# Layer 1's attention-gate modulation vector moved from PE matmuls in the input projection to the DVE accumulation in layer 0's FFN, with the DVE piece schedule respaced

A Trainium2 kernel in raw Bass, reviewed for correctness before it was run.

## The reference

~~~python
import jax, jax.numpy as jnp
from jax import lax
import numpy as np
D_MODEL = 2048
BATCH = 1
SEQ = 128
DEPTH = 2
DEC_BATCH = 1
DEC_SEQ = 128
PAST_LEN = 128
GRID_W = 64
HEAD_DIM = 128
H_A = 6
H_B = 6
KV_B = 2
REP_B = H_B // KV_B
G_C = 4
C_GROUP = 128
W_A = H_A * HEAD_DIM
W_B = H_B * HEAD_DIM
W_C = G_C * C_GROUP
MIX_WIDTH = W_A + W_B + W_C
NA_ROWS = 8
NA_COLS = 16
WIN = 128
BLK = 128
CHUNK = 128
D_FF = -(-8 * D_MODEL // (3 * 256)) * 256
N_MOD = 6
ROPE_BASE = 10000.0
NORM_EPS = 1e-6
ATTN_SCALE = HEAD_DIM ** -0.5
Q_A = 0
K_A = Q_A + W_A
V_A = K_A + W_A
Q_B = V_A + W_A
K_B = Q_B + W_B
V_B = K_B + KV_B * HEAD_DIM
U_C = V_B + KV_B * HEAD_DIM
V_C = U_C + W_C
IN_WIDTH = V_C + W_C
kernel_name = 'hybrid_prefix_diffusion_step'
def rms_norm(x, g):
    x32 = x.astype(jnp.float32)
    y = x32 * lax.rsqrt(jnp.mean(x32 * x32, axis=-1, keepdims=True) + NORM_EPS)
    return (y * g.astype(jnp.float32)).astype(x.dtype)
def layer_norm(x, g, b):
    x32 = x.astype(jnp.float32)
    mu = jnp.mean(x32, axis=-1, keepdims=True)
    xc = x32 - mu
    y = xc * lax.rsqrt(jnp.mean(xc * xc, axis=-1, keepdims=True) + NORM_EPS)
    return (y * g.astype(jnp.float32) + b.astype(jnp.float32)).astype(x.dtype)
def rope_1d(x, pos):
    half = x.shape[-1] // 2
    freqs = ROPE_BASE ** (-jnp.arange(half, dtype=jnp.float32) / half)
    ang = pos.astype(jnp.float32)[:, None] * freqs[None, :]
    cos, sin = jnp.cos(ang), jnp.sin(ang)
    x32 = x.astype(jnp.float32)
    x1, x2 = x32[..., :half], x32[..., half:]
    return jnp.concatenate([x1 * cos - x2 * sin, x1 * sin + x2 * cos], axis=-1).astype(x.dtype)
def axial_rope(x):
    n = x.shape[-2]
    t = jnp.arange(n)
    half = x.shape[-1] // 2
    return jnp.concatenate([rope_1d(x[..., :half], t // GRID_W),
                            rope_1d(x[..., half:], t % GRID_W)], axis=-1)
def modulation(cond, w_mod, b_mod):
    m = jax.nn.silu(cond) @ w_mod + b_mod
    return jnp.split(m[..., None, :], N_MOD, axis=-1)
def split_projection(h, w_in):
    z = h @ w_in
    b, L, _ = z.shape
    def heads(a, nh):
        return a.reshape(b, L, nh, HEAD_DIM).transpose(0, 2, 1, 3)
    q_a = heads(z[..., Q_A:K_A], H_A)
    k_a = heads(z[..., K_A:V_A], H_A)
    v_a = heads(z[..., V_A:Q_B], H_A)
    q_b = z[..., Q_B:K_B].reshape(b, L, KV_B, REP_B, HEAD_DIM).transpose(0, 2, 3, 1, 4)
    k_b = heads(z[..., K_B:V_B], KV_B)
    v_b = heads(z[..., V_B:U_C], KV_B)
    u_c = jax.nn.gelu(z[..., U_C:V_C])
    v_c = jax.nn.gelu(z[..., V_C:IN_WIDTH])
    return q_a, k_a, v_a, q_b, k_b, v_b, u_c, v_c
def merge_heads(o_a, o_b, o_c, w_out):
    b, _, L, _ = o_a.shape
    o_a = o_a.transpose(0, 2, 1, 3).reshape(b, L, W_A)
    o_b = o_b.transpose(0, 3, 1, 2, 4).reshape(b, L, W_B)
    return jnp.concatenate([o_a, o_b, o_c], axis=-1) @ w_out
def context_attention(q, k, v, sink):
    b, g, r, s, d = q.shape
    nq = s // BLK
    qb = jnp.moveaxis(q.reshape(b, g, r, nq, BLK, d), 3, 0)
    def block(qi):
        sc = jnp.einsum('bgrqd,bgkd->bgrqk', qi, k).astype(jnp.float32) * ATTN_SCALE
        if sink is not None:
            sk = jnp.broadcast_to(sink.astype(jnp.float32)[None, :, :, None, None], (b, g, r, BLK, 1))
            sc = jnp.concatenate([sc, sk], axis=-1)
        p = jax.nn.softmax(sc, axis=-1)[..., :s].astype(v.dtype)
        return jnp.einsum('bgrqk,bgkd->bgrqd', p, v)
    out = lax.map(block, qb)
    return jnp.moveaxis(out, 0, 3).reshape(b, g, r, s, d)
def neighbourhood_attention(q, k, v, ck, cv, rpb):
    b, h, n, d = q.shape
    rows = n // GRID_W
    kr = min(NA_ROWS, rows)
    r = jnp.arange(rows)
    row_idx = jnp.clip(r - kr // 2, 0, rows - kr)[:, None] + jnp.arange(kr)[None, :]
    col = jnp.arange(GRID_W)
    c0 = jnp.clip(col - NA_COLS // 2, 0, GRID_W - NA_COLS)
    col_ok = (col[None, :] >= c0[:, None]) & (col[None, :] < c0[:, None] + NA_COLS)
    idx_r = row_idx - r[:, None] + NA_ROWS - 1
    idx_c = jnp.clip(col[None, :] - col[:, None] + NA_COLS - 1, 0, 2 * NA_COLS - 2)
    bias = rpb[:, idx_r[:, None, :, None], idx_c[None, :, None, :]].astype(jnp.float32)
    q5 = q.reshape(b, h, rows, GRID_W, d)
    k_band = k.reshape(b, h, rows, GRID_W, d)[:, :, row_idx]
    v_band = v.reshape(b, h, rows, GRID_W, d)[:, :, row_idx]
    s_loc = jnp.einsum('bhrqd,bhrjkd->bhrqjk', q5, k_band).astype(jnp.float32) * ATTN_SCALE + bias[None]
    s_loc = jnp.where(col_ok[:, None, :], s_loc, -jnp.inf).reshape(b, h, rows, GRID_W, kr * GRID_W)
    s_ctx = jnp.einsum('bhrqd,bhsd->bhrqs', q5, ck).astype(jnp.float32) * ATTN_SCALE
    p = jax.nn.softmax(jnp.concatenate([s_loc, s_ctx], axis=-1), axis=-1).astype(v.dtype)
    p_loc = p[..., :kr * GRID_W].reshape(b, h, rows, GRID_W, kr, GRID_W)
    p_ctx = p[..., kr * GRID_W:]
    out = (jnp.einsum('bhrqjk,bhrjkd->bhrqd', p_loc, v_band)
           + jnp.einsum('bhrqs,bhsd->bhrqd', p_ctx, cv))
    return out.reshape(b, h, n, d)
def window_attention(q, k, v, ck, cv, sink):
    b, g, r, n, d = q.shape
    nb = n // BLK
    span = BLK + 2 * WIN
    pad = ((0, 0), (0, 0), (WIN, WIN), (0, 0))
    kp, vp = jnp.pad(k, pad), jnp.pad(v, pad)
    idx = (jnp.arange(nb) * BLK)[:, None] + jnp.arange(span)[None, :]
    kb, vb = kp[:, :, idx], vp[:, :, idx]
    qb = q.reshape(b, g, r, nb, BLK, d)
    qpos = jnp.arange(n).reshape(nb, BLK)
    kpos = idx - WIN
    ok = ((jnp.abs(qpos[:, :, None] - kpos[:, None, :]) <= WIN)
          & (kpos[:, None, :] >= 0) & (kpos[:, None, :] < n))
    s_loc = jnp.einsum('bgrnqd,bgnkd->bgrnqk', qb, kb).astype(jnp.float32) * ATTN_SCALE
    s_loc = jnp.where(ok, s_loc, -jnp.inf)
    s_ctx = jnp.einsum('bgrnqd,bgsd->bgrnqs', qb, ck).astype(jnp.float32) * ATTN_SCALE
    sk = jnp.broadcast_to(sink.astype(jnp.float32)[None, :, :, None, None, None], (b, g, r, nb, BLK, 1))
    p = jax.nn.softmax(jnp.concatenate([s_loc, s_ctx, sk], axis=-1), axis=-1).astype(v.dtype)
    sc = ck.shape[2]
    out = (jnp.einsum('bgrnqk,bgnkd->bgrnqd', p[..., :span], vb)
           + jnp.einsum('bgrnqs,bgsd->bgrnqd', p[..., span:span + sc], cv))
    return out.reshape(b, g, r, n, d)
def chunk_gmlp(u, v, w_s, b_s, ln_g, ln_b):
    b, L, _ = v.shape
    vn = layer_norm(v, ln_g, ln_b).reshape(b, L // CHUNK, CHUNK, G_C, C_GROUP)
    s = jnp.einsum('gpq,bnqgc->bnpgc', w_s, vn) + b_s.T[None, None, :, :, None]
    return u * s.reshape(b, L, W_C)
def ffn_sublayer(x, shift, scale, gate, g_pre, g_post, w_gate, w_up, w_down):
    h = rms_norm(x, g_pre) * (1 + scale) + shift
    f = (jax.nn.silu(h @ w_gate) * (h @ w_up)) @ w_down
    return x + gate * rms_norm(f, g_post)
def setup_inputs(seed: int = 0) -> dict:
    key = jax.random.key(seed)
    ks = jax.random.split(key, 26)
    def nrm(k, shape, s):
        return jax.random.normal(k, shape, jnp.float32) * s
    D = D_MODEL
    return {
        'x_prompt': nrm(ks[0], (BATCH, SEQ, D), 1.0),
        'x_sample': nrm(ks[1], (DEC_BATCH, DEC_SEQ, D), 1.0),
        'cache_a_k': nrm(ks[2], (DEC_BATCH, DEPTH, H_A, PAST_LEN, HEAD_DIM), 1.0),
        'cache_a_v': nrm(ks[3], (DEC_BATCH, DEPTH, H_A, PAST_LEN, HEAD_DIM), 1.0),
        'cache_b_k': nrm(ks[4], (DEC_BATCH, DEPTH, KV_B, PAST_LEN, HEAD_DIM), 1.0),
        'cache_b_v': nrm(ks[5], (DEC_BATCH, DEPTH, KV_B, PAST_LEN, HEAD_DIM), 1.0),
        'c': nrm(ks[6], (DEC_BATCH, D), 1.0),
        'c_ctx': nrm(ks[7], (D,), 1.0),
        'mod_w': nrm(ks[8], (DEPTH, D, N_MOD * D), 0.5 * D ** -0.5),
        'mod_b': nrm(ks[9], (DEPTH, N_MOD * D), 0.02),
        'norm_mix_pre': 1.0 + nrm(ks[10], (DEPTH, D), 0.05),
        'norm_mix_post': 1.0 + nrm(ks[11], (DEPTH, D), 0.05),
        'norm_ffn_pre': 1.0 + nrm(ks[12], (DEPTH, D), 0.05),
        'norm_ffn_post': 1.0 + nrm(ks[13], (DEPTH, D), 0.05),
        'w_in': nrm(ks[14], (DEPTH, D, IN_WIDTH), D ** -0.5),
        'w_out': nrm(ks[15], (DEPTH, MIX_WIDTH, D), MIX_WIDTH ** -0.5),
        'rpb_a': nrm(ks[16], (DEPTH, H_A, 2 * NA_ROWS - 1, 2 * NA_COLS - 1), 0.3),
        'sink_b': nrm(ks[17], (DEPTH, KV_B, REP_B), 1.0),
        'gmlp_ln_g': 1.0 + nrm(ks[18], (DEPTH, W_C), 0.05),
        'gmlp_ln_b': nrm(ks[19], (DEPTH, W_C), 0.02),
        'gmlp_w': nrm(ks[20], (DEPTH, G_C, CHUNK, CHUNK), CHUNK ** -0.5),
        'gmlp_b': 1.0 + nrm(ks[21], (DEPTH, G_C, CHUNK), 0.1),
        'w_gate': nrm(ks[22], (DEPTH, D, D_FF), D ** -0.5),
        'w_up': nrm(ks[23], (DEPTH, D, D_FF), D ** -0.5),
        'w_down': nrm(ks[24], (DEPTH, D_FF, D), D_FF ** -0.5),
    }
def reference(x_prompt, x_sample, cache_a_k, cache_a_v, cache_b_k, cache_b_v, c, c_ctx,
              mod_w, mod_b, norm_mix_pre, norm_mix_post, norm_ffn_pre, norm_ffn_post,
              w_in, w_out, rpb_a, sink_b, gmlp_ln_g, gmlp_ln_b, gmlp_w, gmlp_b,
              w_gate, w_up, w_down):
    xp = x_prompt
    ka_list, va_list, kb_list, vb_list = [], [], [], []
    for l in range(DEPTH):
        sm, cm, gm, sf, cf, gf = modulation(c_ctx, mod_w[l], mod_b[l])
        h = rms_norm(xp, norm_mix_pre[l]) * (1 + cm) + sm
        q_a, k_a, v_a, q_b, k_b, v_b, u_c, v_c = split_projection(h, w_in[l])
        o_a = context_attention(q_a[:, :, None], k_a, v_a, None)[:, :, 0]
        o_b = context_attention(q_b, k_b, v_b, sink_b[l])
        o_c = chunk_gmlp(u_c, v_c, gmlp_w[l], gmlp_b[l], gmlp_ln_g[l], gmlp_ln_b[l])
        xp = xp + gm * rms_norm(merge_heads(o_a, o_b, o_c, w_out[l]), norm_mix_post[l])
        xp = ffn_sublayer(xp, sf, cf, gf, norm_ffn_pre[l], norm_ffn_post[l], w_gate[l], w_up[l], w_down[l])
        ka_list.append(k_a)
        va_list.append(v_a)
        kb_list.append(k_b)
        vb_list.append(v_b)
    xs = x_sample
    for l in range(DEPTH):
        sm, cm, gm, sf, cf, gf = modulation(c, mod_w[l], mod_b[l])
        h = rms_norm(xs, norm_mix_pre[l]) * (1 + cm) + sm
        q_a, k_a, v_a, q_b, k_b, v_b, u_c, v_c = split_projection(h, w_in[l])
        o_a = neighbourhood_attention(q_a, k_a, v_a, cache_a_k[:, l], cache_a_v[:, l], rpb_a[l])
        o_b = window_attention(axial_rope(q_b), axial_rope(k_b), v_b,
                               cache_b_k[:, l], cache_b_v[:, l], sink_b[l])
        o_c = chunk_gmlp(u_c, v_c, gmlp_w[l], gmlp_b[l], gmlp_ln_g[l], gmlp_ln_b[l])
        xs = xs + gm * rms_norm(merge_heads(o_a, o_b, o_c, w_out[l]), norm_mix_post[l])
        xs = ffn_sublayer(xs, sf, cf, gf, norm_ffn_pre[l], norm_ffn_post[l], w_gate[l], w_up[l], w_down[l])
    new_a_k = jnp.stack(ka_list, axis=1)
    new_a_v = jnp.stack(va_list, axis=1)
    new_b_k = jnp.stack(kb_list, axis=1)
    new_b_v = jnp.stack(vb_list, axis=1)
    return (xp, xs, new_a_k, new_a_v, new_b_k, new_b_v)
_drawn_inputs = setup_inputs
def setup_inputs(seed=0):
    import zlib
    import numpy as np
    out = dict(_drawn_inputs(seed))
    spreads = {}
    factors = {'norm_mix_post': 2.707,
     'norm_ffn_post': 2.92,
     'rpb_a': 5.05,
     'sink_b': 8.0,
     'gmlp_ln_g': 4.256,
     'gmlp_ln_b': 8.0,
     'cache_b_k': 2.89}
    for name, (base, spread) in spreads.items():
        noise = np.random.default_rng([zlib.crc32(name.encode()), seed]).standard_normal(out[name].shape)
        drawn = base * np.exp(spread * noise) if base else spread * noise
        out[name] = __import__('jax').numpy.asarray(drawn.astype(out[name].dtype))
    for name, factor in factors.items():
        out[name] = (out[name] * factor).astype(out[name].dtype)
    return out
~~~

## The kernel before

This version passed the check below.

Parts that the change does not touch are left out, as marked.

~~~python
from contextlib import ExitStack
import numpy as np
import concourse.bass as bass
from concourse import mybir
F32 = mybir.dt.float32
F32R = mybir.dt.float32r
ALU = mybir.AluOpType
ACT = mybir.ActivationFunctionType
AX_X = mybir.AxisListType.X
P = 128
D = 2048
KD = D // P
DEPTH = 2
CH = 512
ND = D // CH
NH = 6
KVB = 2
GC = 4
W_IN = 4608
W_INC = W_IN // CH
Q_A, K_A, V_A, Q_B, K_B, V_B, U_C, V_C = 0, 768, 1536, 2304, 3072, 3328, 3584, 4096
FF = 5632
FFC = FF // CH
GROUPS = [(0, 4), (4, 4), (8, 3)]
NMODC = 6 * D // CH
SCALE = float(P) ** -0.5
EPS = 1e-6
NEG = -1e30
GRID = 64
KB = 2
UNIT = KD // KB
RING = 4
LEFT = 2
LEAD = 4
IN_ONE = {1: range(0, 4), 5: range(4, 8)}
IN_FIRST, IN_SECOND = {3: range(0, 4)}, {3: range(4, 8)}
LOAD_ONE = {0: [0], 1: [1], 2: [2], 3: [3], 4: [4], 5: [5], 6: [6], 7: [7]}
LOAD_FIRST, LOAD_SECOND = ({0: [j], 2: [j + 1], 4: [j + 2], 6: [j + 3]} for j in (0, 4))
MOD_INIT = 2 * ND
MOD_WIN = W_INC // 2
MOD_OUT = ND // 2
MOD_PE = [2, 3, 4, 8, 9, 10]
MOD_DVE = [5, 6, 7, 11]
MPIECES = 2 * KD
FFN_PIECE = [104, 472]
DVE_FIRST = {5: FFN_PIECE[0] + 8, 6: FFN_PIECE[0] + 92, 7: FFN_PIECE[0] + 176, 11: FFN_PIECE[1] + 8}
def dve_piece_at(v, i):
    return DVE_FIRST[v] + 5 * i // 2
def dve_reduce_at(v):
    return dve_piece_at(v, MPIECES - 1)
DVE_PIECES = {dve_piece_at(v, i): (v, i) for v in MOD_DVE for i in range(MPIECES)}
MOD_FETCH = {g - 3: e for g, e in DVE_PIECES.items()}
MOD_REDUCE = {dve_reduce_at(v): v for v in MOD_DVE}
MOD_TAIL = {dve_reduce_at(v) + 2: v for v in MOD_DVE}
MOD_ROW = {dve_reduce_at(v) + 5: v for v in MOD_DVE}
MOD_COLS = {dve_reduce_at(v) + 8: v for v in MOD_DVE}
def dve_op(v, i, s=0):
    return (MOD_DVE.index(v) * MPIECES + i) * 2 + s
def ring_piece(m=None, j=0, v=None, i=0):
    if v is None:
        return m * UNIT + j + MPIECES * sum(d < vector_of(m) for d in MOD_DVE)
    return MOD_INIT * UNIT + MPIECES * (v - 2) + i
def vector_of(m):
    return 0 if m < MOD_INIT else MOD_PE[(m - MOD_INIT) // ND]
GELU_BEFORE = [("turn_ck", 1), ("turn", 1, 1)]
BANKS = ["A0", "A1", "B0", "B1", "M", "X0", "X1", "T"]
def attention_steps():
    def mods(*parts):
        return [(f"mod_{p}",) for p in parts]
    s = mods("first") + [("turn", 0, b) for b in range(5)] + mods("second")
    s += [("score", 0), ("gate",), ("turn_ws",), ("turn_ck", 0), ("turn_ck", 1)] + mods("tail", "first")
    s += [("score", 1)] + [("turn", 1, b) for b in range(3)] + [("soft", 0)] + mods("second")
    s += [("norm_v", 0), ("turn", 1, 3), ("turn", 1, 4), ("value", 0), ("soft", 1)] + mods("tail", "first")
    s += [("score", 2), ("norm_v", 1)] + mods("second") + [("value", 1)] + mods("tail", "first")
    s += [("score", 3), ("soft", 2), ("gate_c", 0), ("gate_c", 1)] + mods("second")
    s += [("value", 2), ("soft", 3), ("turn_c", 0), ("turn_c", 1)] + mods("tail", "first")
    s += [("value", 3)] + mods("second", "tail")
    return s
def mod_ends(m):
# ... lines 80 to 84 left out
QUARTER = 2 * W_INC
# ... lines 86 to 88 left out
START_MOD = {QUARTER * n + r: (2 * n + 2 + i // 2, range(4 * (i % 2), 4 * (i % 2) + 4))
             for n in range(ND - 1) for i, r in enumerate((1, 4, 7, 10))}
START_MOD.update({QUARTER * 2 + 13: (MOD_INIT, range(0, 4)), QUARTER * 2 + 16: (MOD_INIT, range(4, 8))})
START_MOD.update({QUARTER * 3 + r: (MOD_INIT + 1 + i // 2, range(4 * (i % 2), 4 * (i % 2) + 4))
                  for i, r in enumerate((1, 4, 7, 10, 13, 16))})
START_FETCH = {g + 3 + h: (m, js[2 * h:2 * h + 2]) for g, (m, js) in START_MOD.items() for h in range(2)}
def start_chunk(m):
    return (m % 2) * ND + m // 2
def score_banks(n):
    return [range(0, 4), range(4, 6)] if n < 2 else [range(0, 2), range(2, 4), range(4, 6)]
class Plan:
    def __init__(self):
        self.unit, self.mod, self.use = 0, 0, dict.fromkeys(BANKS, 0)
        self.fills, self.fill = dict.fromkeys(BANKS, 0), {}
        self.at = {}
        self.turn_bank = 0
        self.acc_bank = 0
        self.mark(("init",))
        self.take("X0")
        self.mods(MOD_INIT)
        for l in range(DEPTH):
            self.pre(l, 0)
            self.mark((l, "win"))
            self.unit += W_INC
            self.mods(MOD_WIN)
            self.takes(["A0", "A1"], (W_INC + 1) // 2 if l else ND * W_INC // 2)
            self.takes(["B0", "B1"], W_INC // 2 if l else ND * W_INC // 2)
            self.mark((l, "att"))
            self.attention(l)
            self.mark((l, "out"))
            self.unit += ND
            self.takes(["A0", "A1", "B0", "B1"], ND // 2)
            self.mods(MOD_OUT + 1)
            self.pre(l, 1)
            for g, (_, n) in enumerate(GROUPS):
                self.mark((l, "up", g))
                self.unit += 2 * n
                self.takes(["A0", "A1", "B0", "B1", "X0", "X1"], n)
                if g == 1:
                    self.gate(l, 1)
                self.mark((l, "down", g))
                self.unit += n if n < 4 else ND
                self.takes(["A0", "A1", "B0", "B1"], ND // 2)
    def mark(self, key):
        self.at[key] = (self.unit, self.mod, dict(self.use))
    def mods(self, n):
        self.mod += n
        self.takes(["M", "T"], n)
# ... lines 137 to 157 left out
    def attention(self, l):
        uses = []
        for step in attention_steps():
# ... lines 161 to 172 left out
            elif step[0] == "mod_first":
                self.mods(1)
            uses.append((step, banks, mine if step[0] == "mod_first" else mine - 1))
        self.at[(l, "attention")] = uses
def build_program(nc, a):
    plan = Plan()
    TOTAL = plan.unit * UNIT
# ... lines 180 to 183 left out
    with ExitStack() as ctx:
        def sem(name):
            return ctx.enter_context(nc.semaphore(name))
        def sb(name, shape, dt=F32, at=ctx):
            return at.enter_context(nc.sbuf_tensor(name, shape, dt))
        bank = {b: ctx.enter_context(nc.psum_tensor(f"bank_{b}", [P, CH], F32)) for b in BANKS}
# ... lines 190 to 194 left out
        x = sb("x", [P, 2, D])
        xt_hi = sb("xt_hi", [P, KD, 2 * P], F32R)
        with ExitStack() as until_mix:
            gate_ffn = sb("gate_ffn", [P, 2, D], F32, until_mix)
        xt_lo = sb("xt_lo", [P, KD, 2 * P], F32R)
        ffn = ExitStack()
        with ExitStack() as until_ffn:
# ... lines 202 to 257 left out
        PADW = 2 * GRID - 1
        rpb_pad = nc.dram_tensor("rpb_pad", [DEPTH * NH * 3, PADW], F32, kind="Internal").ap()
        rpb_rows = nc.dram_tensor("rpb_rows", [GRID, DEPTH * NH * 3, PADW], F32, kind="Internal").ap()
        gate_rows = nc.dram_tensor("gate_rows", [DEPTH * 2, 2 * KD, P], F32, kind="Internal").ap()
# ... lines 262 to 323 left out
        def z_complete(engine, l):
            for b in ("A0", "A1", "B0", "B1"):
                engine.wait_ge(freed[b], plan.at[(l, "att")][2][b] + 1)
        def vec_count(l, which):
            return 2 * l + which + ND
        N_CONST = 13
        N_ATT = 12
        block = ctx.enter_context(nc.Block())
        @block.sync
        def _(sp):
            def mod_room(q):
                q -= RING
                if q < 0:
                    return
                for v in MOD_DVE:
                    i = q - ring_piece(v=v)
                    if 0 <= i < MPIECES:
                        return sp.wait_ge(acc_step, dve_op(v, i, 1) + 1)
                sp.wait_ge(mod_used, q - MPIECES * sum(ring_piece(v=v) <= q for v in MOD_DVE) + 1)
            def mod_piece(q, lv, k, n):
                src = a["mod_w"][lv, k * P:(k + 1) * P, n:n + KB * CH].rearrange("p (t n) -> p t n", n=CH)
# ... lines 345 to 354 left out
            def chunk(u, w, row0, col, pieces=UNIT, ph=0):
                for j in range(pieces):
                    piece(u, ph + j, w[row0 + j * KB * P:row0 + (j + 1) * KB * P, bass.ds(col, CH)])
            def mod_chunk(m, l, js=range(UNIT), col=None):
                for j in js:
                    q = ring_piece(m, j)
                    if m < MOD_INIT:
# ... lines 362 to 365 left out
                    else:
                        lv, v = divmod(vector_of(m), 6)
                        mod_piece(q, lv, ND * (m % ND) + j // 2, v * D + j % 2 * KB * CH)
            def both(u, w, col, m=0, l=0, behind={}, js=range(UNIT)):
                for j in js:
                    piece(u, j, w[j * KB * P:(j + 1) * KB * P, bass.ds(col, CH)])
                    if j in behind:
                        mod_chunk(m, l, behind[j])
            def first_unit(u, w, col):
                both(u, w, col, js=range(LEAD))
            def both_rest(u, w, col, m, l):
                for j in range(LEAD):
                    mod_chunk(m, l, LOAD_FIRST.get(j, []))
                both(u, w, col, m, l, LOAD_FIRST, range(LEAD, UNIT))
            def start_load(q):
                _, c, j = start_piece(q)
                piece(0, q, a["w_in"][0, j * KB * P:(j + 1) * KB * P, c * CH:(c + 1) * CH])
            for m in range(2):
                mod_chunk(m, 0, range(0, 4), start_chunk(m))
                if m == 0:
                    for q in range(LEAD):
                        start_load(q)
                mod_chunk(m, 0, range(4, 8), start_chunk(m))
            for q in range(LEAD, ND * QUARTER):
                start_load(q)
                if q in START_FETCH:
                    m, js = START_FETCH[q]
                    mod_chunk(m, 0, js, start_chunk(m))
            for q in range(ND * QUARTER, ND * QUARTER + LEAD + 1):
                if q in START_FETCH:
                    m, js = START_FETCH[q]
                    mod_chunk(m, 0, js)
            for l in range(DEPTH):
                if l:
                    u, m, _ = plan.at[(l, "win")]
                    w = a["w_in"][l]
                    both_rest(u, w, 0, m, l)
                    both(u + 1, w, CH, m, l, LOAD_SECOND)
                    for i in range(1, W_INC // 2):
                        both(i * 2 + u, w, i * 2 * CH, i + m, l, LOAD_FIRST)
                        both(i * 2 + (u + 1), w, i * 2 * CH + CH, i + m, l, LOAD_SECOND)
                    both(u + W_INC - 1, w, (W_INC - 1) * CH)
                u, m, _ = plan.at[(l, "out")]
                w = a["w_out"][l]
                first_unit(u, w, 0)
                for step, _, m_att in plan.at[(l, "attention")]:
                    if step[0] == "mod_first":
                        mod_chunk(m_att, l)
                both_rest(u, w, 0, m, l)
                both(u + 1, w, CH, m, l, LOAD_SECOND)
                for i in range(1, ND // 2):
                    both(i * 2 + u, w, i * 2 * CH, i + m, l, LOAD_FIRST)
                    both(i * 2 + (u + 1), w, i * 2 * CH + CH, i + m, l, LOAD_SECOND)
                first_unit(plan.at[(l, "up", 0)][0], a["w_gate"][l], 0)
                mod_chunk(m + MOD_OUT, l)
                for g, (c0, n) in enumerate(GROUPS):
                    u, _, _ = plan.at[(l, "up", g)]
                    both(u, a["w_gate"][l], c0 * CH, js=range(0 if g else LEAD, UNIT))
                    for i in range(0, n - 1):
                        chunk(i * 2 + (u + 1), a["w_up"][l], 0, i * CH + c0 * CH)
                        chunk(i * 2 + (u + 2), a["w_gate"][l], 0, i * CH + (c0 + 1) * CH)
                    chunk(u + 2 * n - 1, a["w_up"][l], 0, (c0 + n - 1) * CH)
                    u, m, _ = plan.at[(l, "down", g)]
# ... lines 429 to 434 left out
                if l + 1 < DEPTH:
                    first_unit(plan.at[(l + 1, "win")][0], a["w_in"][l + 1], 0)
            sp.wait_ge(kv_stored, 16 * 4 * DEPTH)
            for n in range(ND):
# ... lines 439 to 444 left out
        def _(pool):
# ... lines 446 to 487 left out
            for l in range(DEPTH):
                n_rstd += 1
                power(ms[:], rstd[:], ms_ready, n_rstd, rstd_ready)
                pool.wait_ge(xt_ready, xt_count(l, 0))
                pool.wait_ge(w_used, (plan.at[(l, "win")][0] + 4) * UNIT)
                load(ck[:, 0:NH, :], a["cache_a_k"][0, l].rearrange("h k d -> k h d"), att_loaded)
                load(ck[:, NH:, :], a["cache_b_k"][0, l].rearrange("h k d -> k h d"), att_loaded)
# ... lines 495 to 543 left out
        def _(pe):
            def free(b, i):
                pe.wait_ge(freed[b], i + 1)
            def read(b, i):
                pe.wait_ge(freed[b], i + 2)
            def dense(u, pair, i, hi, lo, nk=KD, ph=0, ready=None, m=None, behind={}):
                free(pair + "0", i)
                free(pair + "1", i)
# ... lines 552 to 563 left out
            def dve_vector(g):
                if g in MOD_REDUCE:
                    v = MOD_REDUCE[g]
                    pe.wait_ge(acc_step, dve_op(v, MPIECES))
                    for s in range(2):
                        for c in range(ND):
# ... lines 570 to 582 left out
            def start():
# ... lines 584 to 609 left out
                mod_tail(MOD_INIT + ND - 1)
            def mod(m, js=range(UNIT)):
                if m >= MOD_INIT:
                    return mod_quarter(m, js)
                for j in js:
                    mraw_ready(pe, ring_piece(m, j))
                    for kb in range(KB):
# ... lines 617 to 620 left out
                    mm.then_inc(mod_used, 1)
            def mod_quarter(m, js):
                for j in js[::2]:
                    for i in (j, j + 1):
                        mraw_ready(pe, ring_piece(m, i))
                    k = ND * (m % ND) + j // 2
                    for c in range(ND):
                        mm = pe.matmul(bank["M"][32 * c:32 * c + 32, :], cond[:, 2 * k:2 * k + 32],
                                       mraw[:, ring_piece(m, j + c // 2) % RING, c % 2, :], start=(k == 0), stop=(k == KD - 1))
                        if c % 2:
                            mm.then_inc(mod_used, 1)
            def mod_tail(m):
                if not mod_ends(m):
                    return
# ... lines 635 to 655 left out
            def pre(l, which):
                def ready(k):
                    if k in (1, 3):
                        turn_x(l, which, 2 + k // 2)
# ... lines 660 to 662 left out
                turn_x(l, which, 1)
                return ready
            def gates(l, which):
                pe.wait_ge(gate_ready, 2 * l + which + 1)
# ... lines 667 to 670 left out
            def attention(l):
                got = {}
                for step, banks, m in plan.at[(l, "attention")]:
                    kind = step[0]
                    if kind in ("mod_first", "mod_second"):
                        mod(m, range(UNIT // 2) if kind == "mod_first" else range(UNIT // 2, UNIT))
                    elif kind == "mod_tail":
                        mod_tail(m)
                    elif kind == "gate":
                        gates(l, 0)
# ... lines 681 to 735 left out
                        b, i = banks[0]
                        free(b, i)
                        for g in range(GC):
                            mm = pe.matmul(bank[b][:, g * P:(g + 1) * P], wst[:, g, :],
                                           z[:, s, V_C + g * P:V_C + (g + 1) * P], start=True, stop=True)
                        mm.then_inc(filled[b], 1)
                    elif kind == "turn_c":
                        s = step[1]
                        read(*got[("gate_c", s)][0])
                        turn(*banks[0], [z[:, s, U_C + g * P:U_C + (g + 1) * P] for g in range(GC)])
                    if banks:
                        got[step] = banks
                return got
            pe.wait_ge(const_loaded, 16 * N_CONST)
            pe.wait_ge(freed["X0"], 1)
            for t in range(4):
                mm = pe.transpose(bank["X0"][:, t * P:(t + 1) * P], vrows[:, t, :], ident[:])
            mm.then_inc(filled["X0"], 1)
            pe.wait_ge(cond_ready, 1)
            start()
            for l in range(DEPTH):
                u, m, use = plan.at[(l, "win")]
                def pair(i, ready=None):
                    dense(i * 2 + u, "A", i + use["A0"], xt_hi, xt_lo, ready=ready, m=i + m, behind=IN_FIRST)
                    dense(i * 2 + (u + 1), "B", i + use["B0"], xt_hi, xt_lo, m=i + m, behind=IN_SECOND)
                    mod_tail(i + m)
                if l:
                    pair(0, pre(l, 0))
                    for i in range(1, W_INC // 2):
                        pair(i)
                    dense(u + W_INC - 1, "A", use["A0"] + W_INC // 2, xt_hi, xt_lo)
                got = attention(l)
                u, m, use = plan.at[(l, "out")]
                for step, banks in got.items():
                    if step[0] in ("value", "turn_c"):
                        for b, i in banks[-2:]:
                            read(b, i)
                for i in range(0, ND // 2):
                    dense(i * 2 + u, "A", i + use["A0"], xt_hi, xt_lo, m=i + m, behind=IN_FIRST)
                    dense(i * 2 + (u + 1), "B", i + use["B0"], xt_hi, xt_lo, m=i + m, behind=IN_SECOND)
                    mod_tail(i + m)
                mod(m + MOD_OUT)
                mod_tail(m + MOD_OUT)
                ready = pre(l, 1)
                for g, (c0, n) in enumerate(GROUPS):
                    u, _, use = plan.at[(l, "up", g)]
                    def turn_hidden(i):
                        for s in range(2):
                            read(f"B{s}", i + use[f"B{s}"])
                            turn(f"X{s}", i + use[f"X{s}"], [hid[:, s, t * P:(t + 1) * P] for t in range(4)])
                    dense(u, "A", use["A0"], xt_hi, xt_lo, ready=None if g else ready)
                    for i in range(0, n - 1):
                        dense(i * 2 + (u + 1), "B", i + use["B0"], xt_hi, xt_lo)
                        dense(i * 2 + (u + 2), "A", i + (use["A0"] + 1), xt_hi, xt_lo)
                        turn_hidden(i)
                    dense(u + 2 * n - 1, "B", use["B0"] + n - 1, xt_hi, xt_lo)
                    def hidden_first(k):
                        if k == KB:
# ... lines 794 to 802 left out
                    for i in range(ND):
                        p = "AB"[i % 2]
                        dense(u, p, use2[p + "0"] + i // 2, ht_hi, ht_lo, nk=4 * n, ph=2 * n * i,
                              ready=hidden_ready if i else hidden_first)
        def ahead(split, u, ph=0, pieces=UNIT, between=None, leave=0):
            for j in range(pieces - leave):
                split(u, ph + LEAD + j)
                if between and j == pieces - 1 - max(leave, 1):
                    between()
        def left_over(split, u, ph=0, pieces=UNIT, part=None):
            for j in range(LEFT) if part is None else [part]:
                split(u, ph + LEAD + pieces - LEFT + j)
        def past_end(u, ph):
            return isinstance(u, int) and u * UNIT + ph >= TOTAL
        @block.scalar
        def _(act):
            n_sq = [0]
            n_hi = [0]
            def split(u, ph):
# ... lines 822 to 826 left out
                act.copy(whi[:, ph % RING], raw[:, ph % RING]).then_inc(hi_ready, 1)
                if u * UNIT + ph in MOD_ROW:
                    v = MOD_ROW[u * UNIT + ph]
                    act.wait_ge(acc_read, MOD_DVE.index(v) + 1)
                    row(vector_tail(v))
            def fill_of(b, i):
# ... lines 833 to 838 left out
            def high(dst, src):
                n_hi[0] += 1
                act.copy(dst, src).then_inc(hi_x, 1)
            def mod_row(i):
                if not mod_ends(i):
                    return
# ... lines 845 to 850 left out
            def squares(l, which, m=None):
                for n in range(ND):
                    if m and n == ND - 1:
                        mod_row(m)
                    for s in range(2):
                        if l or which:
                            act.wait_ge(x_new, 16 * l - 8 * (1 - which) + 2 * n + s + 1)
                        square(x[:, s, n * CH:(n + 1) * CH], ssx[:, s, n:n + 1])
            def pre_part(l, which, b):
# ... lines 860 to 869 left out
                for s, (bk, i) in enumerate(uses):
                    act.wait_ge(freed[bk], i + 2)
                    high(xt_hi[:, 4 * b:4 * b + 4, s * P:(s + 1) * P], xtmp[:, b % 2, s])
            def pre(l, which, m=None):
                squares(l, which, m)
# ... lines 875 to 877 left out
            def start():
                for m in range(2):
                    mod_row(m)
                act.wait_ge(vec_ready, 1)
                pre_part(0, 0, 0)
                for q in range(ND * QUARTER):
                    n, r = divmod(q, QUARTER)
                    split(0, q + LEAD)
                    if n + 1 < ND and r in (5, 11):
                        mod_row(2 * n + 2 + (r == 11))
                    if n + 1 < ND and r == 13:
                        act.wait_ge(vec_ready, n + 2)
                        pre_part(0, 0, n + 1)
                mod_row(MOD_INIT + ND - 1)
            def attention(l):
                z_complete(act, l)
                for step, banks, m in plan.at[(l, "attention")]:
                    kind = step[0]
                    if step in GELU_BEFORE:
                        s = GELU_BEFORE.index(step)
                        act.activation(z[:, s, U_C:W_IN], z[:, s, U_C:W_IN], ACT.Gelu_apprx_tanh).then_inc(gelu_ready, 1)
                    if kind == "mod_second":
                        mod_row(m)
                    elif kind in ("turn", "turn_ck", "turn_ws"):
                        b, i = banks[0]
# ... lines 903 to 923 left out
                    elif kind == "value":
# ... lines 925 to 931 left out
                        for (b, i), heads in zip(banks[-2:], (range(0, 4), range(4, 6))):
                            fill_of(b, i)
                            k = len(heads)
                            k0 = ty * NH + heads[0]
                            high(xt_hi[:, k0:k0 + k, s * P:(s + 1) * P], four(bank[b][:])[:, 0:k, :])
                    elif kind == "turn_c":
                        s = step[1]
                        b, i = banks[0]
                        fill_of(b, i)
                        high(xt_hi[:, 12:16, s * P:(s + 1) * P], four(bank[b][:]))
            def exp_last(n):
                act.activation(esink[:, n, 0:1], nmax[:, n, 0:1], ACT.Copy).then_inc(exp_ready, 1)
            act.wait_ge(freed["X0"], 2)
            act.activation(silu_c[:].rearrange("p c t -> p (c t)"), vcols[:, 3 * P:3 * P + 2 * KD],
                           ACT.Silu).then_inc(silu_ready, 1)
            for j in range(LEAD):
                split(0, j)
            act.wait_ge(x_loaded, 32)
            squares(0, 0)
            start()
            for l in range(DEPTH):
                u, m, _ = plan.at[(l, "win")]
                if l:
                    pre(l, 0)
                    ahead(split, u)
                    ahead(split, u + 1, between=lambda: mod_row(m))
                    for i in range(1, W_INC // 2):
                        ahead(split, i * 2 + u)
                        ahead(split, i * 2 + (u + 1), between=lambda: mod_row(i + m))
                    ahead(split, u + W_INC - 1)
                attention(l)
                u, m, use = plan.at[(l, "out")]
                for i in range(ND):
                    ahead(split, u + i, between=(lambda: mod_row(m + i // 2)) if i % 2 else None,
                          leave=LEFT if i == ND - 1 else 0)
                    act.wait_ge(w_used, (u + i + 1) * UNIT)
                    b = f"{'AB'[i % 2]}0"
                    act.copy(f[:, 0, i * CH:(i + 1) * CH], bank[b][:]).then_inc(freed[b], 1)
                    for s in range(2):
                        b = f"{'AB'[i % 2]}{s}"
                        act.wait_ge(freed[b], use[b] + i // 2 + 2)
                        square(f[:, s, i * CH:(i + 1) * CH], ssq[:, s, i:i + 1])
                left_over(split, u + ND - 1)
                pre(l, 1, m + MOD_OUT)
                for g, (c0, n) in enumerate(GROUPS):
                    u, _, use = plan.at[(l, "up", g)]
                    def silu(u, i, first=False):
                        act.wait_ge(w_used, u * UNIT + UNIT)
                        if not (first and g == 0 and l == 0):
                            act.wait_ge(freed["B1"], i + (use["B1"] + 1))
                        for s in range(2):
                            act.activation(sil[:, s, :], bank[f"A{s}"][:], ACT.Silu).then_inc(freed[f"A{s}"], 1)
                    def hidden_high(i):
                        for s in range(2):
                            act.wait_ge(filled[f"X{s}"], i + (use[f"X{s}"] + 1))
                            act.wait_ge(x_loaded, 32)
                            act.copy(ht_hi[:, bass.ds(i * 4, 4), s * P:(s + 1) * P],
                                     four(bank[f"X{s}"][:])).then_inc(ht_hi_ready, 1)
                    ahead(split, u)
                    silu(u, 0, True)
                    for i in range(0, n - 1):
                        ahead(split, i * 2 + (u + 1))
                        ahead(split, i * 2 + (u + 2))
                        silu(i * 2 + (u + 2), i + 1)
                        hidden_high(i)
                    ahead(split, u + 2 * n - 1)
                    hidden_high(n - 1)
                    u, _, use2 = plan.at[(l, "down", g)]
                    for i in range(ND):
                        if n == 4:
                            ahead(split, u + i)
                            act.wait_ge(w_used, (u + i + 1) * UNIT)
                        else:
                            ahead(split, u, 2 * n * i, 2 * n, leave=LEFT if i == ND - 1 else 0)
                            act.wait_ge(w_used, u * UNIT + 2 * n * (i + 1))
                        for s in range(2):
# ... lines 1008 to 1016 left out
        def _(dve):
# ... lines 1018 to 1023 left out
            def split(u, ph):
# ... lines 1025 to 1031 left out
                g = u * UNIT + ph
                if g in MOD_COLS:
                    vector_cols(MOD_COLS[g])
                if g in DVE_PIECES:
                    accumulate(*DVE_PIECES[g])
            def accumulate(v, i):
# ... lines 1038 to 1040 left out
                w = mraw[:, q % RING].rearrange("p t n -> p (t n)")
                if i == 0 and MOD_DVE.index(v):
                    dve.wait_ge(acc_read, MOD_DVE.index(v))
                for s in range(2):
                    c = cond[:, 2 * k + s:2 * k + s + 1]
# ... lines 1046 to 1052 left out
            def fill_of(b, i):
                dve.wait_ge(filled[b], plan.fill.get((b, i), i + 1) if isinstance(i, int) else i + 1)
            def mod_cols(i, col=None):
                if not mod_ends(i):
                    return
# ... lines 1058 to 1174 left out
            def attention(l):
# ... lines 1176 to 1178 left out
                for step, banks, m in plan.at[(l, "attention")]:
                    kind = step[0]
                    if kind == "mod_tail":
                        mod_cols(m)
                    elif kind == "gate":
                        gates(l, 0)
# ... lines 1185 to 1229 left out
                    elif kind == "value":
# ... lines 1231 to 1237 left out
                        for (b, i), heads in zip(banks[-2:], (range(0, 4), range(4, 6))):
                            k = len(heads)
                            k0 = ty * NH + heads[0]
                            t = (slice(None), slice(k0, k0 + k), slice(s * P, (s + 1) * P))
                            low(xt_lo[t], four(bank[b][:])[:, 0:k, :], xt_hi[t], freed[b])
                    elif kind == "norm_v":
                        s = step[1]
# ... lines 1245 to 1263 left out
                    elif kind == "turn_c":
                        s = step[1]
                        b, i = banks[0]
                        t = (slice(None), slice(12, 16), slice(s * P, (s + 1) * P))
                        low(xt_lo[t], four(bank[b][:]), xt_hi[t], freed[b])
            dve.memset(vrows, 0.0).then_inc(vrows_clear, 1)
            dve.memset(minus_half[:], -0.5)
# ... lines 1271 to 1274 left out
            ins.then_inc(ones_ready, 1)
            for b in BANKS:
                dve.memset(clear[:, BANKS.index(b):BANKS.index(b) + 1], 0.0).then_inc(freed[b], 1)
            fill_of("X0", 0)
            dve.tensor_copy(vcols[:], bank["X0"][:]).then_inc(freed["X0"], 1)
            link(dve.memset(rsel4[:], 0.0))
            dve.wait_ge(const_loaded, 16 * N_CONST)
            for c in range(ND):
                q = slice(32 * c, 32 * c + 32)
                ins = dve.tensor_copy(rsel4[q, 2 * c:2 * c + 2], rsel[q, :])
            ins.then_inc(rsel4_ready, 1)
            dve.wait_ge(silu_ready, 1)
            dve.tensor_copy(cond[:, 0:2 * KD].rearrange("p (t c) -> p t c", c=2),
                            silu_c[:].rearrange("p c t -> p t c")).then_inc(cond_ready, 1)
            for j in range(LEAD):
                split(0, j)
            normalise(0, 0)
            start()
            for l in range(DEPTH):
                if l:
                    pre(l, 0, lambda: left_over(split, u, 2 * n * (ND - 1), 2 * n, 1))
                u, m, use = plan.at[(l, "win")]
                def pair(i):
                    ahead(split, i * 2 + u)
                    read_out(i * 2 + u, i * 2 * CH, "A")
                    ahead(split, i * 2 + (u + 1))
                    read_out(i * 2 + (u + 1), i * 2 * CH + CH, "B")
                    mod_cols(i + m)
                if l:
                    for i in range(W_INC // 2):
                        pair(i)
                    ahead(split, u + W_INC - 1)
                    read_out(u + W_INC - 1, (W_INC - 1) * CH, "A")
                gate_vector(l, 0)
                attention(l)
                u, m, use = plan.at[(l, "out")]
                for i in range(ND):
                    ahead(split, u + i, leave=LEFT if i == ND - 1 else 0)
                    dve.wait_ge(w_used, (u + i + 1) * UNIT)
                    b = f"{'AB'[i % 2]}1"
                    dve.tensor_copy(f[:, 1, i * CH:(i + 1) * CH], bank[b][:]).then_inc(freed[b], 1)
                    if i % 2:
                        mod_cols(m + i // 2)
                    gated(l, 0, i)
                post(l, 0, lambda: left_over(split, u + ND - 1, part=0))
                def last_mod():
                    mod_cols(m + MOD_OUT)
                    norm_vectors(l, 1)
                normalise(l, 1, last_mod)
                pre(l, 1, lambda: left_over(split, u + ND - 1, part=1))
                for g, (c0, n) in enumerate(GROUPS):
                    u, _, use = plan.at[(l, "up", g)]
# ... lines 1327 to 1339 left out
                    first = 2 * (FFC * l + c0)
                    ahead(split, u)
                    for i in range(0, n - 1):
                        ahead(split, i * 2 + (u + 1))
                        multiply(i * 2 + (u + 1), i)
                        ahead(split, i * 2 + (u + 2))
                        hidden_low(i, first)
                    ahead(split, u + 2 * n - 1)
                    multiply(u + 2 * n - 1, n - 1)
                    if g == 1:
# ... lines 1350 to 1354 left out
                    for i in range(ND):
                        if n == 4:
                            ahead(split, u + i)
                            dve.wait_ge(w_used, (u + i + 1) * UNIT)
                        else:
                            ahead(split, u, 2 * n * i, 2 * n, leave=LEFT if i == ND - 1 else 0)
                            if i:
                                gated(l, 1, i - 1)
# ... lines 1363 to 1368 left out
                gated(l, 1, ND - 1)
                post(l, 1, lambda: left_over(split, u, 2 * n * (ND - 1), 2 * n, 0))
                if l + 1 < DEPTH:
                    normalise(l + 1, 0, lambda: norm_vectors(l + 1, 0))
_INS = ['x_prompt', 'x_sample', 'cache_a_k', 'cache_a_v', 'cache_b_k', 'cache_b_v', 'c', 'c_ctx', 'mod_w', 'mod_b',
        'norm_mix_pre', 'norm_mix_post', 'norm_ffn_pre', 'norm_ffn_post', 'w_in', 'w_out', 'rpb_a', 'sink_b',
        'gmlp_ln_g', 'gmlp_ln_b', 'gmlp_w', 'gmlp_b', 'w_gate', 'w_up', 'w_down']
_OUTS = [(1, 128, 2048), (1, 128, 2048), (1, 2, 6, 128, 128), (1, 2, 6, 128, 128), (1, 2, 2, 128, 128), (1, 2, 2, 128, 128)]
# ... lines 1377 to 1396 left out
def kernel(**inputs):
# ... lines 1398 to 1401 left out
    for name, v in [(n, inputs[n]) for n in _INS] + list(constants().items()):
        v = np.ascontiguousarray(v)
        arrays[f"in_{name}"] = v
        args[name] = nc.dram_tensor(f"in_{name}", v.shape, F32, kind="ExternalInput").ap()
    for i, shape in enumerate(_OUTS):
        args[f"out_{i}"] = nc.dram_tensor(f"out_{i}", shape, F32, kind="ExternalOutput").ap()
# ... lines 1408 to 1411 left out
~~~

## The change

The layer 1 input projection shares PE time and weight-DMA time with modulation vector 8, the attention gate of layer 1. The change accumulates vector 8 on the vector engine during layer 0's FFN, next to vectors 5, 6 and 7, so that projection streams only its own weights. The 128 DVE pieces are spread evenly over 252 FFN weight pieces, and the row and column steps are shifted so that the last vector finishes around the layer boundary. The plan takes no modulation chunks for the layer 1 projection, and the four engine loops drop theirs.

~~~diff
--- before.py
+++ after.py
@@ -38,23 +38,25 @@
 LOAD_FIRST, LOAD_SECOND = ({0: [j], 2: [j + 1], 4: [j + 2], 6: [j + 3]} for j in (0, 4))
 MOD_INIT = 2 * ND
 MOD_WIN = W_INC // 2
 MOD_OUT = ND // 2
-MOD_PE = [2, 3, 4, 8, 9, 10]
-MOD_DVE = [5, 6, 7, 11]
+MOD_PE = [2, 3, 4, 9, 10]
+MOD_DVE = [5, 6, 7, 8, 11]
 MPIECES = 2 * KD
 FFN_PIECE = [104, 472]
-DVE_FIRST = {5: FFN_PIECE[0] + 8, 6: FFN_PIECE[0] + 92, 7: FFN_PIECE[0] + 176, 11: FFN_PIECE[1] + 8}
+DVE_SPAN = 252
 def dve_piece_at(v, i):
-    return DVE_FIRST[v] + 5 * i // 2
+    if v == 11:
+        return FFN_PIECE[1] + 8 + 5 * i // 2
+    return FFN_PIECE[0] + 7 + DVE_SPAN * (MPIECES * MOD_DVE.index(v) + i) // (4 * MPIECES - 1)
 def dve_reduce_at(v):
     return dve_piece_at(v, MPIECES - 1)
 DVE_PIECES = {dve_piece_at(v, i): (v, i) for v in MOD_DVE for i in range(MPIECES)}
 MOD_FETCH = {g - 3: e for g, e in DVE_PIECES.items()}
 MOD_REDUCE = {dve_reduce_at(v): v for v in MOD_DVE}
 MOD_TAIL = {dve_reduce_at(v) + 2: v for v in MOD_DVE}
-MOD_ROW = {dve_reduce_at(v) + 5: v for v in MOD_DVE}
-MOD_COLS = {dve_reduce_at(v) + 8: v for v in MOD_DVE}
+MOD_ROW = {dve_reduce_at(v) + 3: v for v in MOD_DVE}
+MOD_COLS = {dve_reduce_at(v) + 9: v for v in MOD_DVE}
 def dve_op(v, i, s=0):
     return (MOD_DVE.index(v) * MPIECES + i) * 2 + s
 def ring_piece(m=None, j=0, v=None, i=0):
     if v is None:
@@ -109,9 +111,9 @@
         for l in range(DEPTH):
             self.pre(l, 0)
             self.mark((l, "win"))
             self.unit += W_INC
-            self.mods(MOD_WIN)
+            self.mods(0 if l else MOD_WIN)
             self.takes(["A0", "A1"], (W_INC + 1) // 2 if l else ND * W_INC // 2)
             self.takes(["B0", "B1"], W_INC // 2 if l else ND * W_INC // 2)
             self.mark((l, "att"))
             self.attention(l)
@@ -396,16 +398,13 @@
                     m, js = START_FETCH[q]
                     mod_chunk(m, 0, js)
             for l in range(DEPTH):
                 if l:
-                    u, m, _ = plan.at[(l, "win")]
+                    u, _, _ = plan.at[(l, "win")]
                     w = a["w_in"][l]
-                    both_rest(u, w, 0, m, l)
-                    both(u + 1, w, CH, m, l, LOAD_SECOND)
-                    for i in range(1, W_INC // 2):
-                        both(i * 2 + u, w, i * 2 * CH, i + m, l, LOAD_FIRST)
-                        both(i * 2 + (u + 1), w, i * 2 * CH + CH, i + m, l, LOAD_SECOND)
-                    both(u + W_INC - 1, w, (W_INC - 1) * CH)
+                    both(u, w, 0, js=range(LEAD, UNIT))
+                    for i in range(1, W_INC):
+                        both(i + u, w, i * CH)
                 u, m, _ = plan.at[(l, "out")]
                 w = a["w_out"][l]
                 first_unit(u, w, 0)
                 for step, _, m_att in plan.at[(l, "attention")]:
@@ -753,13 +752,12 @@
             mm.then_inc(filled["X0"], 1)
             pe.wait_ge(cond_ready, 1)
             start()
             for l in range(DEPTH):
-                u, m, use = plan.at[(l, "win")]
+                u, _, use = plan.at[(l, "win")]
                 def pair(i, ready=None):
-                    dense(i * 2 + u, "A", i + use["A0"], xt_hi, xt_lo, ready=ready, m=i + m, behind=IN_FIRST)
-                    dense(i * 2 + (u + 1), "B", i + use["B0"], xt_hi, xt_lo, m=i + m, behind=IN_SECOND)
-                    mod_tail(i + m)
+                    dense(i * 2 + u, "A", i + use["A0"], xt_hi, xt_lo, ready=ready)
+                    dense(i * 2 + (u + 1), "B", i + use["B0"], xt_hi, xt_lo)
                 if l:
                     pair(0, pre(l, 0))
                     for i in range(1, W_INC // 2):
                         pair(i)
@@ -949,17 +947,13 @@
             act.wait_ge(x_loaded, 32)
             squares(0, 0)
             start()
             for l in range(DEPTH):
-                u, m, _ = plan.at[(l, "win")]
+                u, _, _ = plan.at[(l, "win")]
                 if l:
                     pre(l, 0)
-                    ahead(split, u)
-                    ahead(split, u + 1, between=lambda: mod_row(m))
-                    for i in range(1, W_INC // 2):
-                        ahead(split, i * 2 + u)
-                        ahead(split, i * 2 + (u + 1), between=lambda: mod_row(i + m))
-                    ahead(split, u + W_INC - 1)
+                    for i in range(W_INC):
+                        ahead(split, i + u)
                 attention(l)
                 u, m, use = plan.at[(l, "out")]
                 for i in range(ND):
                     ahead(split, u + i, between=(lambda: mod_row(m + i // 2)) if i % 2 else None,
@@ -1292,15 +1286,14 @@
             start()
             for l in range(DEPTH):
                 if l:
                     pre(l, 0, lambda: left_over(split, u, 2 * n * (ND - 1), 2 * n, 1))
-                u, m, use = plan.at[(l, "win")]
+                u, _, use = plan.at[(l, "win")]
                 def pair(i):
                     ahead(split, i * 2 + u)
                     read_out(i * 2 + u, i * 2 * CH, "A")
                     ahead(split, i * 2 + (u + 1))
                     read_out(i * 2 + (u + 1), i * 2 * CH + CH, "B")
-                    mod_cols(i + m)
                 if l:
                     for i in range(W_INC // 2):
                         pair(i)
                     ahead(split, u + W_INC - 1)
~~~

## The check

The check is the build for the chip, then a run in the instruction-level simulator with its race detector on. The run must end, and the outputs must be finite and agree with the reference within bounds. The ways it can end:

A. it passes
B. a data race: two accesses to the same memory (SBUF, PSUM or DRAM) that nothing orders, a PSUM bank conflict among them
C. a semaphore race: a wait that different increments can meet, or an increment or clear that is not ordered with a wait and can change what the wait sees
D. deadlock or hang: instructions wait on each other for ever, whether the build finds the cycle, the simulator stops, or the run times out
E. NaN or inf turns up in an output or on the way
F. wrong values: finite, but they differ from the reference by more than the check allows
G. a read of memory that was never written or still holds another tile's data, or an access out of bounds
H. the build refuses the kernel: no space, an operand or instruction that the hardware rules do not allow, or a check of the builder such as low-precision accumulation
I. the chip stops the program with an error

## The review, before the run

**Chunk counts.** `MOD_PE` now has 5 vectors, or 20 chunks. Layer 0 takes 4 (win) + 5 (attention) + 3 (out) = 12, and layer 1 takes 0 + 5 + 3 = 8. Layer 1 attention therefore starts at m = 20, still a multiple of ND. Vector 9 ends on the fourth attention chunk and vector 10 on `m + MOD_OUT` = 27, so the tails stay on their old steps. SP, PE, ACT and DVE all drop the win modulation together.

**Ring order.** `ring_piece` gives vector 8 pieces 256–287. Vector 9 starts at 160 + 128 = 288, vector 10 at 320 and vector 11 at 352, so there is no gap or overlap. `mod_room` for vector 11's first piece looks at 348 and asks for `mod_used` >= 221, which is m = 27, j = 4. For vector 9's first pieces it waits on `acc_step` of vector 8, at most 256. Both are reached.

**Piece positions.** Layer 0's FFN spans pieces 104–367.
- First positions are 111, 174, 237 and 301 for vectors 5, 6, 7 and 8. Reduces are at 172, 236, 299 and 363.
- The step 252/127 is above 1, so the keys of `DVE_PIECES` are distinct.
- The first fetch is at 108. SP issues `mod_chunk(m + MOD_OUT, l)` after pieces 104–107 and before 108, so ring order holds.
- The last fetch is at 360, before the layer ends.

**Single accumulator, now with little slack.** This deserves the least trust. Vector 7 starts at DVE split 237, one piece after vector 6's reduce at 236. `dve.wait_ge(acc_read, MOD_DVE.index(v))` orders the overwrite after the PE read. PE at 236 needs `acc_step` >= 128, which accumulate(6, 31) supplies in split 236, earlier in DVE order. It also needs hi and lo of piece 236 and bank A, freed by ACT after unit 27. None of these lies behind split 237, so no cycle forms. The pairs 172/174 and 299/301 check the same way.

**ACT row at +3.** ACT waits for `acc_read` inside split(reduce+3), after its hi copy has been issued. That split needs PE through reduce-1 only.
- For vector 8, split 366 is the first that ACT issues in down chunk 3. PE at 363 needs pair B, read out in chunk 1.
- PE's tail at 365 then finds its row coming from ACT, which waits for nothing past 363.
- For vector 5, split 175 follows `hidden_high(n - 1)`, so the last hidden turn is not held up.

**SP blocking.** A fetch at P(i)-3 waits for accumulate i-4, at P(i)-8 or P(i)-7. That is no later than the DVE split SP already needs for its raw slot. Between vectors 6 and 7, the first fetch that depends on vector 6's reduce is (7, 4), at 242, well after PE's 236.

**Columns of vector 8.** Key 363 + 9 = 372 falls past the layer boundary. It is reached by `ahead(split, u)` in `pair(0)` of layer 1 (46*8 + 4). That is before `gate_vector(1, 0)` in DVE order and after PE's tail at 365. Bank T is next written by vector 9's tail in attention. Vector 5 is ready at 181, before group 1's gate, and vector 7 at 308, before `norm_vectors(1, 0)`.

**Bank M.** PE's tail needs the ACT row, so the next write into M follows ACT's read. Every tail (174, 238, 301, 365) precedes the next reduce or modulation matmul. No PE/ACT collision of the kind the Trainium skill's PSUM page describes is opened.

**Layer 1 SP loads.** `both(u, w, 0, js=range(LEAD, UNIT))` continues after `first_unit`'s four pieces, and units 1–8 follow in full. The PE, ACT and DVE loops still cover nine units.

**Numerics.** Vector 8 takes the existing path of the other DVE vectors, with fp32 sums.

**Left uncertain.** The bodies of `vector_tail`, `vector_cols` and the reduce are not visible. Other vectors of both layers, including gates 5 and 11, already use them. Tails still run in ascending vector order.

Chances: A 88%, B 3%, C 1%, D 4%, E 0.5%, F 2%, G 0.5%, H 0.5%, I 0.5%.
Forecast: A

## The result

The version passed the check. It also gave the right result on a Trainium2 chip.

## An earlier try

An earlier version of this change deadlocked:

~~~text
DeadlockException: Deadlock detected!
simulate(): machine quiescent with 16 timeline(s) still parked — deadlock:
  core 0 I-14836: parked on SemWait { wait: SyncWait { sync_type: semaphore, id: 119, ant_name: Some("raw_landed_3"), wait_mode: sem_ge_imm, wait_value: Some(432), wait_reg: None }, receive_overhead_ns: 4 }
  core 0 I-18091: parked on SemWait { wait: SyncWait { sync_type: semaphore, id: 146, ant_name: Some("sq_ready"), wait_mode: sem_ge_imm, wait_value: Some(24), wait_reg: None }, receive_overhead_ns: 7 }
  core 0 I-18093: parked on DeviceAcquire { device: Engine { engine: DVE, component: WAIT_STAGE }, role: OTHER, parts: DeviceParts { mask: 65535, mode: 0 } }
  core 0 I-18095: parked on DeviceAcquire { device: Engine { engine: DVE, component: WAIT_STAGE }, role: OTHER, parts: DeviceParts { mask: 65535, mode: 0 } }
  core 0 I-18097: parked on DeviceAcquire { device: Engine { engine: DVE, component: WAIT_STAGE }, role: OTHER, parts: DeviceParts { mask: 65535, mode: 0 } }
  core 0 I-18099: parked on DeviceAcquire { device: Engine { engine: DVE, component: WAIT_STAGE }, role: OTHER, parts: DeviceParts { mask: 65535, mode: 0 } }
[cut]
~~~

From that version to this one:

~~~diff
--- before.py
+++ after.py
@@ -37,29 +37,30 @@
 LOAD_ONE = {0: [0], 1: [1], 2: [2], 3: [3], 4: [4], 5: [5], 6: [6], 7: [7]}
 LOAD_FIRST, LOAD_SECOND = ({0: [j], 2: [j + 1], 4: [j + 2], 6: [j + 3]} for j in (0, 4))
 MOD_INIT = 2 * ND
 MOD_WIN = W_INC // 2
 MOD_OUT = ND // 2
 MOD_PE = [2, 3, 4, 9, 10]
 MOD_DVE = [5, 6, 7, 8, 11]
 MPIECES = 2 * KD
 FFN_PIECE = [104, 472]
-DVE_FIRST = {5: FFN_PIECE[0] + 5, 6: FFN_PIECE[0] + 69, 7: FFN_PIECE[0] + 133, 8: FFN_PIECE[0] + 197,
-             11: FFN_PIECE[1] + 8}
+DVE_SPAN = 252
 def dve_piece_at(v, i):
-    return DVE_FIRST[v] + (5 * i // 2 if v == 11 else 2 * i)
+    if v == 11:
+        return FFN_PIECE[1] + 8 + 5 * i // 2
+    return FFN_PIECE[0] + 7 + DVE_SPAN * (MPIECES * MOD_DVE.index(v) + i) // (4 * MPIECES - 1)
 def dve_reduce_at(v):
     return dve_piece_at(v, MPIECES - 1)
 DVE_PIECES = {dve_piece_at(v, i): (v, i) for v in MOD_DVE for i in range(MPIECES)}
 MOD_FETCH = {g - 3: e for g, e in DVE_PIECES.items()}
 MOD_REDUCE = {dve_reduce_at(v): v for v in MOD_DVE}
 MOD_TAIL = {dve_reduce_at(v) + 2: v for v in MOD_DVE}
-MOD_ROW = {dve_reduce_at(v) + 4: v for v in MOD_DVE}
+MOD_ROW = {dve_reduce_at(v) + 3: v for v in MOD_DVE}
 MOD_COLS = {dve_reduce_at(v) + 9: v for v in MOD_DVE}
 def dve_op(v, i, s=0):
     return (MOD_DVE.index(v) * MPIECES + i) * 2 + s
 def ring_piece(m=None, j=0, v=None, i=0):
     if v is None:
         return m * UNIT + j + MPIECES * sum(d < vector_of(m) for d in MOD_DVE)
     return MOD_INIT * UNIT + MPIECES * (v - 2) + i
 def vector_of(m):
     return 0 if m < MOD_INIT else MOD_PE[(m - MOD_INIT) // ND]
~~~

## Which parts matter

Each of these was run through the same check:

- the change without its part at lines 42 to 48 (from `MOD_PE = [2, 3, 4, 8, 9, 10]`) of the kernel before: deadlocked ("DeadlockException: Deadlock detected! / simulate(): machine quiescent with 38 timeline(s) still parked — deadlock: /   core 0 I-1461: parked on SemWait { wait: SyncWait { sync_type: semaphore, id: 124, ant_name: Some("mod_used"), wait_mode: sem_ge_imm, wait_value: Some(165), wait_reg: None }, receive_overhead_ns: 0 }")
- the change without its part at lines 55 to 56 (from `MOD_ROW = {dve_reduce_at(v) + 5: v for v in MOD_DVE}`) of the kernel before: passed the check
- the change without its part at lines 113 to 407 (from `self.mods(MOD_WIN)`) of the kernel before: was refused by the build ("IndexError: list index out of range /   line 362, in mod_chunk: q = ring_piece(m, j) /   line 63, in ring_piece: return m * UNIT + j + MPIECES * sum(d < vector_of(m) for d in MOD_DVE)")

## Why

**Where the first fetch falls.** The earlier try decides this place. Layer 0's FFN begins at weight piece 104. SP loads pieces 104–107 in `first_unit(plan.at[(l, "up", 0)][0], a["w_gate"][l], 0)`. It then calls `mod_chunk(m + MOD_OUT, l)`, chunk 19, which is ring pieces 152–159. Piece 108 follows.

In the earlier try vector 5 began at 104 + 5 = 109, so `MOD_FETCH` put its first fetch at 106, inside `first_unit`. That fetch is ring piece 160, and `mod_room(160)` looks back `RING` = 4 pieces, so it waits for `mod_used` >= 157. PE can reach 157 only after using piece 156, and SP issues that piece in `mod_chunk`, later in its own code order. SP thus waits for PE, and PE waits for a load that stands behind SP's wait.

The tool text fits. `raw_landed_3` at 432 is 16 × 27, the twenty-seventh piece in slot 3, which is piece 26 × 4 + 3 = 107. That piece comes right after the early fetch. SP's own wait is not among the printed lines, and the body of `piece` is left out.

The final version starts at 104 + 7 = 111, so the first fetch is at 108, the first piece after `mod_chunk`. There is no slack: by the same count a start at 110 would fetch at 107 and stall (not run).

**Chunk counts.** `MOD_PE` has five vectors, or 20 chunks: 12 in layer 0 and 8 in layer 1. `self.mods(0 if l else MOD_WIN)` and the shorter SP loop must go with it.
- With the old plan and SP loop kept, layer 1 attention starts at chunk 24. Its fifth chunk is 28, and (28 - 8) // 4 = 5 indexes past the list, which is the printed `IndexError`.
- With the old `MOD_PE`, `MOD_DVE` and spacing kept, the run deadlocked on `mod_used` >= 165. There vector 8 would lie on chunks 20–23, in layer 1 attention. The wait belongs to ring piece 264, chunk 21's first, and asks for chunk 20's piece 4. Which engine stopped before that piece is not shown.

**One accumulator for five vectors.** Vector 7's first piece is at 237, one after vector 6's reduce at 236. `dve.wait_ge(acc_read, MOD_DVE.index(v))` keeps the overwrite behind PE's read. `pe.wait_ge(acc_step, dve_op(v, MPIECES))` keeps that read behind all 64 steps of the vector, at a count of 128 for vector 6. Accumulation of (6, 31) precedes that of (7, 0) on DVE, so PE's wait asks for nothing behind the overwrite.

**The end of vector 8.** Its reduce is at 363 and its last fetch at 360, both inside layer 0's FFN, which ends at 367. The columns, at 372, are reached by `ahead(split, i * 2 + u)` in layer 1's `pair(0)`, ahead of `gate_vector(l, 0)` in DVE order.

The shifted row and column offsets are not what makes it hold. With the old +5 and +8 the version also passed. For vector 8 those are splits 368 and 371, which come before layer 1's `pair(0)` because splits run `LEAD` ahead.

**Numerics.** Vector 8 goes from PE sums to the DVE path that vectors 5–7 and 11 already use. The check and the chip accepted the values.

**Not settled.** The bodies of the reduce, `vector_tail` and `vector_cols` are left out. The early fetch was not isolated by a run, since the spacing and the row offset changed in the same step. The row offset is unlikely to matter, because +3 and +5 both pass with the new spacing.

## On a chip

This version also gave the right result on a Trainium2 chip, so for values the question was answered there. A simulator pass does not show that the new schedule is faster on the chip, and nothing shown measures that.

## The review in hindsight

The forecast of A was right. The deciding step was: "The first fetch is at 108. SP issues `mod_chunk(m + MOD_OUT, l)` after pieces 104–107 and before 108, so ring order holds." The earlier try broke exactly that order, with its first fetch at 106. The count that vector 8 takes ring pieces 256–287, and that layer 1 attention starts at chunk 20, agrees with what failed when parts were left out.

One real flaw is in the ranking. The review gave "Single accumulator, now with little slack" the least trust and left the start of the schedule as one bullet. Its own numbers showed that the start has no slack at all: the fetch sits on the first legal piece. The accumulator handover is held by two semaphore waits, while the start rests on constants: the 7, less the fetch lead of 3, must not fall below `LEAD`.

The review also spent a section on "ACT row at +3". Its conclusion was sound, but the run with the old offsets passed too, so that shift did not decide the result.

## What to carry to other kernels

When a prefetch schedule is respaced, work out the earliest fetch, lead included, and place it in the issuing queue's code order against the other loads that share its ring. A fetch that waits for an older ring piece which the same queue issues later blocks that queue for good. When work moves from one list to another, change the plan's counts together with the lists and the loops: here the schedule part without the counts was refused by the build, and the counts without the schedule part deadlocked.
